# A change to a kernel

A Trainium2 kernel in Tile for eight cores. Each change is traced through the code before it is run; then its result is given, and at the end why.

## The inputs

From the reference program:

~~~python
D_MODEL = 1024
BATCH = 1
SEQ = 512
DEPTH = 1
D_MIX = D_MODEL
D_A = D_MIX // 2
A_GROUPS = 4
A_DH = D_A // A_GROUPS
A_CHUNK = 128
D_B = D_MIX - D_A
B_HEADS = 8
B_DH = D_B // B_HEADS
B_BLOCK = 256
B_TOPK = 3
B_QCHUNK = 64
D_IN_PROJ = 2 * D_A + 3 * D_B
D_PLE = 256
N_GROUPS = 4
EXP_PER_GROUP = 8
N_EXPERTS = N_GROUPS * EXP_PER_GROUP
D_FF_EXP = 256
TOP_K_EXP = 2
MOE_TCHUNK = 2048
EPS = 1e-6
NEG = -1e30
kernel_name = "hymba_gmlp_moba_hiermoe_block"
_drawn_inputs = setup_float32
def setup_float32(seed: int = 0) -> dict:
    key = jax.random.key(0)
    ks = jax.random.split(key, 24)
    f = jnp.float32
    nrm = lambda k, shape, s: jax.random.normal(k, shape, f) * s
    gain = lambda k, shape: 1.0 + 0.05 * jax.random.normal(k, shape, f)
    L = DEPTH
    return {
        "x": jax.random.normal(ks[0], (BATCH, SEQ, D_MODEL), f),
        "p": jax.random.normal(ks[1], (DEPTH, BATCH, SEQ, D_PLE), f),
        "g_mix": gain(ks[2], (L, D_MODEL)),
        "w_in": nrm(ks[3], (L, D_MODEL, D_IN_PROJ), D_MODEL ** -0.5),
        "g_v_a": gain(ks[4], (L, D_A)),
        "w_s": nrm(ks[5], (L, A_GROUPS, A_CHUNK, A_CHUNK), A_CHUNK ** -0.5),
        "b_s": 1.0 + 0.1 * jax.random.normal(ks[6], (L, A_GROUPS, A_CHUNK), f),
        "g_q": gain(ks[7], (L, B_DH)),
        "g_k": gain(ks[8], (L, B_DH)),
        "g_out_a": gain(ks[9], (L, D_A)),
        "g_out_b": gain(ks[10], (L, D_B)),
        "w_out": nrm(ks[11], (L, D_MIX, D_MODEL), D_MIX ** -0.5),
        "g_ffn": gain(ks[12], (L, D_MODEL)),
        "w_group": nrm(ks[13], (L, D_MODEL, N_GROUPS), D_MODEL ** -0.5),
        "w_expert": nrm(ks[14], (L, D_MODEL, N_EXPERTS), D_MODEL ** -0.5),
        "w_gate_e": nrm(ks[15], (L, N_EXPERTS, D_MODEL, D_FF_EXP), D_MODEL ** -0.5),
        "w_up_e": nrm(ks[16], (L, N_EXPERTS, D_MODEL, D_FF_EXP), D_MODEL ** -0.5),
        "w_down_e": nrm(ks[17], (L, N_EXPERTS, D_FF_EXP, D_MODEL), D_FF_EXP ** -0.5),
        "g_ple": gain(ks[18], (L, D_MODEL)),
        "w_ple": nrm(ks[19], (L, D_PLE, D_MODEL), D_PLE ** -0.5),
        "w_ple_gate": nrm(ks[20], (L, D_MODEL, D_MODEL), D_MODEL ** -0.5),
    }
def setup_float32(seed=0):
    import zlib
    import numpy as np
    out = dict(_drawn_inputs(seed))
    spreads = {}
    factors = {'g_ple': 8.0}
    for name, (base, spread) in spreads.items():
        noise = np.random.default_rng([zlib.crc32(name.encode()), seed]).standard_normal(out[name].shape)
        drawn = base * np.exp(spread * noise) if base else spread * noise
        out[name] = __import__('jax').numpy.asarray(drawn.astype(out[name].dtype))
    for name, factor in factors.items():
        out[name] = (out[name] * factor).astype(out[name].dtype)
    return out
def setup_inputs():
    return {k: jnp.asarray(v).astype(jnp.bfloat16) for k, v in setup_float32(0).items()}
~~~

## The kernel

This version passes the check below. Parts that the changes do not touch are left out, as marked.

~~~python
import concourse.bass as bass
from concourse import mybir
from concourse.masks import make_identity
# ... lines 4 to 9 stand in the diff
ALL = ("core_a", "core_b", "hbm")
GRP = ("core_a", "core_b")
RG = [list(range(8))]
EPS = 1e-6
NEG = -1e30
def input_shard_spec():
    return {
        "p": (None, None, ALL, None),
# ... lines 18 to 26 stand in the diff
    V, A, G, T, S = nc.vector, nc.scalar, nc.gpsimd, nc.tensor, nc.sync
# ... lines 28 to 34 stand in the diff
            if tag is None:
                return sb.tile(shape, dt, name=name)
            return sb.tile(shape, dt, name=name, tag=tag, bufs=bufs)
# ... lines 38 to 44 stand in the diff
                T.matmul(wmb[:], lhsT=ones[:], rhs=ones[:].unsqueeze(1).to_broadcast([128, 4, 128]), start=True, stop=True)
        ones = st([128, 128], BF, "ones")
        V.memset(ones[:], 1.0)
        g_raw = st([8, 128], BF, "g_raw")
        A.dma_start(out=g_raw[:], in_=ins["g_mix"][0].rearrange("(k p) -> k p", p=128))
        x_sb = st([128, 4, 1024], BF, "x_sb", "x8")
        xv = ins["x"][0].rearrange("(n p) d -> p n d", p=128)
        for j in range(4):
            S.dma_start(out=x_sb[:, j], in_=xv[:, j])
        w = st([128, 8, 384], BF, "w")
        W = ins["w_in"][0].rearrange("(k p) c -> p k c", p=128)
        own = pid * 64
        S.dma_start(out=w[:, :, 0:64], in_=W[:, :, bass.ds(own, 64)])
        S.dma_start(out=w[:, :, 64:192], in_=W[:, :, bass.ds(512 + (pid // 2) * 128, 128)])
        for i in range(3):
            S.dma_start(out=w[:, :, 192 + i * 64:256 + i * 64], in_=W[:, :, bass.ds(1024 + 512 * i + own, 64)])
        idn = st([128, 128], BF, "idn")
        make_identity(nc, idn[:])
        r_raw = st([32, 128], BF, "r_raw")
        V.memset(r_raw[:], 0.0)
        ws_raw = st([128, 128], BF, "ws_raw")
        gv_b = st([128, 64], BF, "gv_b")
        G.dma_start(out=r_raw[24:25, 0:64], in_=ins["g_q"][0:1])
        G.dma_start(out=r_raw[25:26, 0:64], in_=ins["g_k"][0:1])
        G.dma_start(out=r_raw[26:27], in_=ins["b_s"][0])
        G.dma_start(out=ws_raw[:], in_=ins["w_s"][0, 0])
        G.dma_start(out=gv_b[:], in_=ins["g_v_a"][0:1].to_broadcast([128, 64]))
        cmask = st([128, 128], BF, "cmask")
        V.memset(cmask[:], 0.0)
        G.affine_select(out=cmask[:], in_=cmask[:], compare_op=ALU.is_ge, fill=NEG, base=0,
                        pattern=[[-1, 128]], channel_multiplier=1)
        G.dma_start(out=r_raw[0:8], in_=ins["g_ffn"][0].rearrange("(k p) -> k p", p=128))
        G.dma_start(out=r_raw[8:16], in_=ins["g_ple"][0].rearrange("(k p) -> k p", p=128))
        G.dma_start(out=r_raw[16:24, 0:64], in_=ins["g_out_a"][0].rearrange("(k p) -> k p", p=64))
        G.dma_start(out=r_raw[16:24, 64:128], in_=ins["g_out_b"][0].rearrange("(k p) -> k p", p=64))
        epst = st([128, 1], F32, "epst")
        V.memset(epst[:], EPS)
        hones = st([128, 128], BF, "hones")
        V.memset(hones[:], 0.0)
        V.memset(hones[0:64, 0:64], 1.0)
        V.memset(hones[64:128, 64:128], 1.0)
# ... lines 86 to 93 stand in the diff
        S.dma_start(out=xo_raw[:], in_=ins["x"][0, bass.ds(own, 64)])
        wo = st([128, 8, 1024], BF, "wo")
        S.dma_start(out=wo[0:64], in_=ins["w_out"][0, 0:512].rearrange("(r p) d -> p r d", p=64))
        S.dma_start(out=wo[64:128], in_=ins["w_out"][0, 512:1024].rearrange("(r p) d -> p r d", p=64))
        wr = st([128, 8, 36], BF, "wr")
        S.dma_start(out=wr[:, :, 0:32], in_=ins["w_expert"][0].rearrange("(k p) e -> p k e", p=128))
        S.dma_start(out=wr[:, :, 32:36], in_=ins["w_group"][0].rearrange("(k p) e -> p k e", p=128))
        p_sb = st([64, 256], BF, "p_sb")
        S.dma_start(out=p_sb[:], in_=ins["p"][0, 0])
        wp = st([128, 2, 1024], BF, "wp")
        S.dma_start(out=wp[:], in_=ins["w_ple"][0].rearrange("(k p) d -> p k d", p=128))
        wg = st([128, 4, 8, 256], BF, "wg")
        wu = st([128, 4, 8, 256], BF, "wu")
        wd = st([128, 4, 2, 1024], BF, "wd")
        wpg = st([128, 8, 1024], BF, "wpg")
        slots = {"g": (wg, "w_gate_e"), "u": (wu, "w_up_e"), "d": (wd, "w_down_e")}
        def load_w(names, gate=None):
            for nm in names.split():
                if nm[0] == "p":
                    h = int(nm[1])
                    dst = wpg[:, 4 * h:4 * h + 4]
                    src = ins["w_ple_gate"][0, 512 * h:512 * h + 512].rearrange("(k p) d -> p k d", p=128)
# ... lines 116 to 122 stand in the diff
        load_w("g0 u0 d0 g1 u1")
        A.preload_act_table_set("natural_log_exp_and_others")
        warm(5)
        t = pt("gt")
        T.transpose(t[:, 0:8], g_raw[:], idn[0:8, 0:8])
        gmx = st([128, 8], F32, "gmx")
        V.tensor_copy(gmx[:], t[:, 0:8])
        xT = st([128, 8, 512], BF, "xT", "xT8")
        junk = st([128, 1024], BF, "junk", "junk")
        ssx = st([128, 4], F32, "ssx")
        for j in range(4):
            t = pt("xt")
            for k in range(8):
                T.transpose(t[:, k * 128:(k + 1) * 128], x_sb[:, j, k * 128:(k + 1) * 128], idn[:])
            V.tensor_tensor(xT[:, :, j * 128:(j + 1) * 128], t[:].rearrange("p (k q) -> p k q", k=8),
                            gmx[:].unsqueeze(2).to_broadcast([128, 8, 128]), op=ALU.mult)
            A.activation(junk[:], x_sb[:, j], AF.Square, accum_out=ssx[:, j:j + 1])
            warm(1)
        rsx = st([128, 4], F32, "rsx")
        lnx = st([128, 4], F32, "lnx")
        A.activation(lnx[:], ssx[:], AF.Ln, bias=epst[:, 0:1], scale=1.0 / 1024)
        A.activation(rsx[:], lnx[:], AF.Exp, scale=-0.5)
        A.preload_act_table(AF.Gelu_apprx_tanh)
        ga = st([128, 4, 192], BF, "ga")
        qkv = st([128, 4, 3, 64], BF, "qkv")
        for i in range(4):
            a = pm("pa")
            for k in range(8):
                T.matmul(a[:, 0:192], lhsT=xT[:, k, i * 128:(i + 1) * 128], rhs=w[:, k, 0:192], start=k == 0, stop=k == 7)
            A.activation(ga[:, i], a[:, 0:192], AF.Gelu_apprx_tanh, scale=rsx[:, i:i + 1])
        A.preload_act_table_set("natural_log_exp_and_others")
        ssqk = st([128, 4, 2], F32, "ssqk")
        sqk = st([128, 4, 128], BF, "sqk")
        for i in range(4):
            a = pm("pb")
            for k in range(8):
                T.matmul(a[:, 0:192], lhsT=xT[:, k, i * 128:(i + 1) * 128], rhs=w[:, k, 192:384], start=k == 0, stop=k == 7)
            A.activation(sqk[:, i], a[:, 0:128], AF.Square, scale=rsx[:, i:i + 1])
            V.reduce_sum(ssqk[:, i], sqk[:, i].rearrange("p (a b) -> p a b", a=2), axis=AX)
            V.tensor_scalar(qkv[:, i].rearrange("p a b -> p (a b)"), a[:, 0:192], rsx[:, i:i + 1], None, op0=ALU.mult)
        lnq = st([128, 8], F32, "lnq")
        rsqk = st([128, 4, 2], F32, "rsqk")
        A.activation(lnq[:], ssqk[:].rearrange("p i a -> p (i a)"), AF.Ln, bias=epst[:, 0:1], scale=1.0 / 64)
        A.activation(rsqk[:].rearrange("p i a -> p (i a)"), lnq[:], AF.Exp, scale=-0.5)
        qn = st([128, 4, 2, 64], BF, "qn")
        V.tensor_tensor(qn[:], qkv[:, :, 0:2], rsqk[:].unsqueeze(3).to_broadcast([128, 4, 2, 64]), op=ALU.mult)
        t = pt("gt2")
        T.transpose(t[:, 0:32], r_raw[:], idn[0:32, 0:32])
        gT = st([128, 32], F32, "gT")
        V.tensor_copy(gT[:], t[:, 0:32])
        gqk = st([64, 1], F32, "gqk")
        V.scalar_tensor_tensor(out=gqk[:], in0=gT[0:64, 24:25], scalar=0.125, in1=gT[0:64, 25:26], op0=ALU.mult, op1=ALU.mult)
        wst = st([128, 128], BF, "wst")
        G.affine_select(out=ws_raw[:], in_=ws_raw[:], compare_op=ALU.is_ge, fill=0.0, base=0,
                        pattern=[[-1, 128]], channel_multiplier=1)
        t = pt("wt")
        T.transpose(t[:, 0:128], ws_raw[:], idn[:])
        V.tensor_copy(wst[:], t[:, 0:128])
        gav = ga[:, :, 64:192]
        sqv = st([128, 4, 128], BF, "sqv")
        V.tensor_tensor(sqv[:], gav, gav, op=ALU.mult)
        ssv = st([128, 4], F32, "ssv")
        V.reduce_sum(ssv[:], sqv[:], axis=AX)
        rsv = st([128, 4], F32, "rsv")
        lnv = st([128, 4], F32, "lnv")
        A.activation(lnv[:], ssv[:], AF.Ln, bias=epst[:, 0:1], scale=1.0 / 128)
        A.activation(rsv[:], lnv[:], AF.Exp, scale=-0.5)
        warm(4)
        tk = pt("tk")
        tq = pt("tq")
        for a, tt in ((1, tk), (0, tq)):
            for i in range(4):
                T.transpose(tt[0:64, i * 128:(i + 1) * 128], qn[:, i, a], idn[:])
        qT = st([64, 512], BF, "qT")
        kT = st([64, 512], BF, "kT")
        A.activation(kT[:], tk[0:64, 0:512], AF.Copy)
        V.tensor_scalar(qT[:], tq[0:64, 0:512], gqk[:, 0:1], None, op0=ALU.mult)
        warm(2)
        nmx = st([128, 4], F32, "nmx")
        rsum = st([128, 4], F32, "rsum")
# ... lines 203 to 205 left out
        for i in (3, 2, 1, 0):
            n = (i + 1) * 128
            s = sc[i] = pm("sc")
            T.matmul(s[:, 0:n], lhsT=qT[:, i * 128:n], rhs=kT[:, 0:n], start=True, stop=False)
            T.matmul(s[:, i * 128:n], lhsT=idn[:], rhs=cmask[:], start=False, stop=True)
            V.tensor_reduce(nmx[:, i:i + 1], s[:, 0:n], axis=AX, op=ALU.max, negate=True)
            pr[i] = st([128, n], BF, "pr%d" % i)
            A.activation(pr[i][:], s[:, 0:n], AF.Exp, bias=nmx[:, i:i + 1], accum_out=rsum[:, i:i + 1])
            V.reciprocal(rinv[:, i:i + 1], rsum[:, i:i + 1])
            V.tensor_scalar(pr[i][:], pr[i][:], rinv[:, i:i + 1], None, op0=ALU.mult)
        vn = st([128, 4, 64], BF, "vn")
        for i in range(4):
            V.scalar_tensor_tensor(out=vn[:, i], in0=ga[:, i, bass.ds(64 + vhalf, 64)], scalar=rsv[:, i:i + 1], in1=gv_b[:], op0=ALU.mult, op1=ALU.mult)
        mx = pm("mx")
        T.matmul(mx[:, 0:256], lhsT=wst[:], rhs=vn[:].rearrange("p i b -> p (i b)"), start=True, stop=True)
        ya = st([128, 4, 64], BF, "ya")
        V.scalar_tensor_tensor(out=ya[:], in0=mx[:, 0:256].rearrange("p (i b) -> p i b", i=4), scalar=gT[:, 26:27], in1=ga[:, :, 0:64], op0=ALU.add, op1=ALU.mult)
        warm(4)
        yT = st([128, 512], BF, "yT", "yT")
        o = pm("o")
# ... lines 226 to 229 left out
        def pv(i):
            for b in range(i + 1):
                T.matmul(o[64:128, i * 128:(i + 1) * 128], lhsT=qkv[:, b, 2], rhs=prT[i][:, b * 128:(b + 1) * 128], start=b == 0, stop=b == i)
        tp = pt("tp")
        for i in (3, 2):
            for b in range(i + 1):
                T.transpose(tp[:, (3 - i) * 512 + b * 128:(3 - i) * 512 + (b + 1) * 128], pr[i][:, b * 128:(b + 1) * 128], idn[:])
            n = (i + 1) * 128
            if i == 3:
                V.tensor_copy(prT3[:], tp[:, 0:n])
            else:
                A.activation(prT2[:], tp[:, 512:512 + n], AF.Copy)
        ty = pt("ty")
        for i in range(4):
            T.transpose(ty[0:64, i * 128:(i + 1) * 128], ya[:, i], idn[:])
        A.activation(yT[0:64], ty[0:64, 0:512], AF.Copy)
        pv(3)
        tp = pt("tp1")
        for i in (1, 0):
            for b in range(i + 1):
                T.transpose(tp[:, (1 - i) * 256 + b * 128:(1 - i) * 256 + (b + 1) * 128], pr[i][:, b * 128:(b + 1) * 128], idn[:])
        V.tensor_copy(prT10[:], tp[:, 0:384])
        pv(2)
        A.activation(yT[64:128, 256:512], o[64:128, 256:512], AF.Copy)
        pv(1)
        pv(0)
        V.tensor_copy(yT[64:128, 0:256], o[64:128, 0:256])
        yr = st([128, 8, 64], BF, "yr")
        with tc.collective(replica_groups=RG, shared_outs=[yr[:]], sems=1) as cc:
            (rv,) = cc.sems
            inc = cc.remote_dma_broadcast_einops(yr[:], yT[:], remote_sem=rv, rearrange="R p (S t) -> S p R t")
            cc.wait_inc(rv, inc, acquire=[yr[:]])
        def bk(g):
            return g.unsqueeze(2).to_broadcast([128, 8, 64])
        def bt(r):
            return r.unsqueeze(1).to_broadcast([128, 8, 64])
        def colsum_rsqrt(s, n, name):
            ln = st([128, 64], F32, name + "l")
            rs = st([128, 64], F32, name + "r")
            A.activation(ln[:], s[:, 0:64], AF.Ln, bias=epst[:, 0:1], scale=1.0 / n)
            A.activation(rs[:], ln[:], AF.Exp, scale=-0.5)
            return rs
        t = pt("xot")
        for k in range(8):
            T.transpose(t[:, k * 64:(k + 1) * 64], xo_raw[:, k * 128:(k + 1) * 128], idn[0:64, 0:64])
        xo = st([128, 8, 64], BF, "xo")
        V.tensor_copy(xo[:].rearrange("p k t -> p (k t)"), t[:, 0:512])
        tpp = pt("tpp")
        for k in range(2):
            T.transpose(tpp[:, k * 64:(k + 1) * 64], p_sb[:, k * 128:(k + 1) * 128], idn[0:64, 0:64])
        pTs = st([128, 2, 64], BF, "pTs")
        V.tensor_copy(pTs[:].rearrange("p k t -> p (k t)"), tpp[:, 0:128])
        pp = pm("pp")
        for m in range(8):
            for k in range(2):
                T.matmul(pp[:, m * 64:(m + 1) * 64], lhsT=wp[:, k, m * 128:(m + 1) * 128], rhs=pTs[:, k], start=k == 0, stop=k == 1)
        ple = st([128, 8, 64], BF, "ple")
        A.activation(ple[:].rearrange("p m t -> p (m t)"), pp[:], AF.Copy)
        wrf = st([128, 8, 36], F32, "wrf")
        V.tensor_tensor(wrf[:], wr[:], gT[:, 0:8].unsqueeze(2).to_broadcast([128, 8, 36]), op=ALU.mult)
        warm(6)
        ysq = st([128, 8, 64], BF, "ysq", "sq")
        V.tensor_tensor(ysq[:], yr[:], yr[:], op=ALU.mult)
        s = pm("cs")
        for k in range(8):
            T.matmul(s[:, 0:64], lhsT=hones[:], rhs=ysq[:, k], start=k == 0, stop=k == 7)
        rsy = colsum_rsqrt(s, 512, "rsy")
        yg = st([128, 8, 64], F32, "yg")
        V.tensor_tensor(yg[:], yr[:], bk(gT[:, 16:24]), op=ALU.mult)
        yn = st([128, 8, 64], BF, "yn")
        V.tensor_tensor(yn[:], yg[:], bt(rsy[:]), op=ALU.mult)
        load_w("d1 g2 u2 d2", yr[0:1, 0, 0:1])
        warm(5)
        h = st([128, 8, 64], F32, "h")
        hg = st([128, 8, 64], BF, "hg")
        hsq = st([128, 8, 64], BF, "hsq", "sq")
        ph = [pm("pha"), pm("phb")]
        for hh in range(2):
            m4 = slice(4 * hh, 4 * hh + 4)
            for m in range(4):
                for r in range(8):
                    T.matmul(ph[hh][:, m * 64:(m + 1) * 64], lhsT=wo[:, r, (4 * hh + m) * 128:(4 * hh + m + 1) * 128], rhs=yn[:, r], start=r == 0, stop=r == 7)
            V.tensor_tensor(h[:, m4], ph[hh][:, 0:256].rearrange("p (m t) -> p m t", m=4), xo[:, m4], op=ALU.add)
# ... lines 313 to 320 stand in the diff
                T.transpose(th[0:64, (k % 4) * 128:(k % 4 + 1) * 128], hg[:, k], idn[:])
            if hh:
                V.tensor_copy(snd[:, 512:1024], th[0:64, 0:512])
            else:
                A.activation(snd[:, 0:512], th[0:64, 0:512], AF.Copy)
        for k in range(8):
            T.matmul(pl[0:64, 0:36], lhsT=h[:, k], rhs=wrf[:, k], start=k == 0, stop=k == 7)
        for k in range(8):
            T.matmul(ph2[0:64, 0:1], lhsT=hsq[:, k], rhs=ones[:, 0:1], start=k == 0, stop=k == 7)
        hx = st([128, 4, 1024], BF, "hx", "x8")
        with tc.collective(replica_groups=RG, shared_outs=[hx[:]], sems=1) as cc:
            (rv,) = cc.sems
            inc = cc.remote_dma_broadcast_einops(hx[:], snd[:], remote_sem=rv, repeat="R (j p) f -> S (R p) j f", sizes={"j": 4})
            cc.wait_inc(rv, inc, acquire=[hx[:]])
        lnh = st([64, 1], F32, "lnh")
# ... lines 336 to 342 stand in the diff
        gm = st([64, 8], F32, "gm")
        gi = st([64, 8], U32, "gi")
        V.max(gm[:], lg[:, 32:40])
        ngm = st([64, 1], F32, "ngm")
        V.tensor_scalar(ngm[:], gm[:, 0:1], -1.0, None, op0=ALU.mult)
        gex = st([64, 4], F32, "gex")
        gsum = st([64, 1], F32, "gsum")
        A.activation(gex[:], lg[:, 32:36], AF.Exp, bias=ngm[:, 0:1], accum_out=gsum[:])
        V.max_index(gi[:], gm[:], lg[:, 32:40])
        gif = st([64, 1], F32, "gif")
        V.tensor_copy(gif[:], gi[:, 0:1])
        pen = st([64, 4], F32, "pen")
        V.tensor_scalar(pen[:], iota32[:, 0:4], gif[:, 0:1], NEG, op0=ALU.not_equal, op1=ALU.mult)
        em = st([64, 4, 8], F32, "em")
        V.tensor_tensor(em[:], lg[:, 0:32].rearrange("p (g e) -> p g e", g=4), pen[:].unsqueeze(2).to_broadcast([64, 4, 8]), op=ALU.add)
        e8 = st([64, 8], F32, "e8")
        ei = st([64, 8], U32, "ei")
        emf = em[:].rearrange("p g e -> p (g e)")
        V.max(e8[:], emf)
        dl = st([64, 1], F32, "dl")
        V.tensor_tensor(dl[:], e8[:, 1:2], e8[:, 0:1], op=ALU.subtract)
        ex = st([64, 1], F32, "ex")
        A.activation(ex[:], dl[:], AF.Exp)
        A.preload_act_table(AF.Silu)
        V.max_index(ei[:], e8[:], emf)
        eif = st([64, 2], F32, "eif")
        V.tensor_copy(eif[:], ei[:, 0:2])
        den = st([64, 1], F32, "den")
        V.scalar_tensor_tensor(out=den[:], in0=ex[:], scalar=1.0, in1=gsum[:], op0=ALU.add, op1=ALU.mult)
        cw = st([64, 2], F32, "cw")
        V.reciprocal(cw[:, 0:1], den[:])
        V.tensor_tensor(cw[:, 1:2], cw[:, 0:1], ex[:], op=ALU.mult)
        c1 = st([64, 32], F32, "c1")
        c2 = st([64, 32], F32, "c2")
        cmb = st([64, 33], BF, "cmb")
        V.tensor_copy(cmb[:, 32:33], rsh[:])
        V.tensor_scalar(c1[:], iota32[:], eif[:, 0:1], cw[:, 0:1], op0=ALU.is_equal, op1=ALU.mult)
        V.tensor_scalar(c2[:], iota32[:], eif[:, 1:2], cw[:, 1:2], op0=ALU.is_equal, op1=ALU.mult)
        V.tensor_tensor(cmb[:, 0:32], c1[:], c2[:], op=ALU.add)
        cx = st([128, 4, 33], BF, "cx")
        with tc.collective(replica_groups=RG, shared_outs=[cx[:]], sems=1) as cc:
            (rv,) = cc.sems
            inc = cc.remote_dma_broadcast_einops(cx[:], cmb[:], remote_sem=rv, repeat="R (j p) f -> S (R p) j f", sizes={"j": 4})
            cc.wait_inc(rv, inc, acquire=[cx[:]])
        load_w("g3 u3 d3 p0 p1", cx[0:1, 0, 0:1])
# ... lines 388 to 508 stand in the diff
        recs = [rec[:, a:a + n].rearrange("p m t2 t -> p (m t2 t)").rearrange("p (R f) -> p R f", R=8) for a, n in pieces]
        mo = st([128, 8, 512], BF, "mo", "mo", 1)
        mos = [mo[:, a:a + n].rearrange("p m f -> p (m f)").rearrange("p (S m t) -> p S m t", S=8, m=n) for a, n in pieces]
        with tc.collective(replica_groups=RG, shared_outs=[r for r in recs], sems=3) as cc:
            incs = []
# ... lines 514 to 521 stand in the diff
                cc.wait_inc(cc.sems[i], incs[i], acquire=[recs[i]])
        h2 = st([128, 8, 64], F32, "h2")
        qsq = st([128, 8, 64], BF, "qsq", "sq")
        hp = st([128, 8, 64], BF, "hp")
        s = pm("cs")
        pg = [pm("pga"), pm("pgb")]
        warm(3)
        for i, (a, n) in enumerate(pieces):
            mm = slice(a, a + n)
            pr2 = pm("pr2")
            for r in range(8):
                T.matmul(pr2[:, 0:n * 64], lhsT=idn[:], rhs=recs[i][:, r], start=r == 0, stop=r == 7)
            V.tensor_tensor(h2[:, mm], pr2[:, 0:n * 64].rearrange("p (m t) -> p m t", m=n), h[:, mm], op=ALU.add)
            A.activation(qsq[:, mm], h2[:, mm], AF.Square)
            V.tensor_tensor(hp[:, mm], h2[:, mm], gT[:, 8 + a:8 + a + n].unsqueeze(2).to_broadcast([128, n, 64]), op=ALU.mult)
            for k in range(a, a + n):
                T.matmul(s[:, 0:64], lhsT=ones[:], rhs=qsq[:, k], start=k == 0, stop=k == 7)
            if i == 1:
                continue
            k0, k1 = (0, 4) if i == 0 else (4, 8)
            for m in range(8):
                for k in range(k0, k1):
                    T.matmul(pg[i // 2][:, m * 64:(m + 1) * 64], lhsT=wpg[:, k, m * 128:(m + 1) * 128], rhs=hp[:, k], start=k == k0, stop=k == k1 - 1)
        rsp = colsum_rsqrt(s, 1024, "rsp")
        A.preload_act_table(AF.Sigmoid)
        zl = st([128, 8, 64], F32, "zl")
        V.tensor_copy(zl[:].rearrange("p m t -> p (m t)"), pg[0][:])
        z = st([128, 8, 64], F32, "z")
        sg = st([128, 8, 64], BF, "sg")
        oT = st([128, 8, 64], BF, "oT")
        fin = [st([64, 512], BF, "fin%d" % i) for i in range(2)]
        fxt = st([128, 2, 4, 512], BF, "fxt", "x8")
        fx = [fxt[:, 0], fxt[:, 1]]
        ov = outs[0][0].rearrange("(P j) d -> P j d", j=4)
        with tc.collective(replica_groups=RG, shared_outs=fx, sems=2) as cc:
            incs = []
            for hh in range(2):
                m4 = slice(4 * hh, 4 * hh + 4)
                rb = rsp[:].unsqueeze(1).to_broadcast([128, 4, 64])
                V.tensor_tensor(z[:, m4], pg[1][:, 256 * hh:256 * hh + 256].rearrange("p (m t) -> p m t", m=4), zl[:, m4], op=ALU.add)
                V.tensor_tensor(z[:, m4], z[:, m4], rb, op=ALU.mult)
                A.activation(sg[:, m4], z[:, m4], AF.Sigmoid)
                V.tensor_tensor(sg[:, m4], sg[:, m4], ple[:, m4], op=ALU.mult)
                V.tensor_tensor(oT[:, m4].rearrange("p m (j q) -> p m q j", j=4), sg[:, m4].rearrange("p m (q j) -> p m q j", j=4), h2[:, m4].rearrange("p m (q j) -> p m q j", j=4), op=ALU.add)
                to = pt("to")
                for m in range(4):
                    T.transpose(to[0:64, m * 128:(m + 1) * 128], oT[:, 4 * hh + m], idn[:])
                if hh:
                    A.activation(fin[hh][:], to[0:64, 0:512], AF.Copy)
                else:
                    V.tensor_copy(fin[hh][:], to[0:64, 0:512])
                incs.append(cc.remote_dma_broadcast_einops(fx[hh], fin[hh][:], remote_sem=cc.sems[hh], repeat="R (j p) f -> S (R p) j f", sizes={"j": 4}))
            for hh in range(2):
                cc.wait_inc(cc.sems[hh], incs[hh], acquire=[fx[hh]])
        for hh in range(2):
            (S if hh else A).dma_start(out=ov[:, :, 512 * hh:512 * hh + 512], in_=fx[hh])
~~~

## The check

Each version is built for the chip and then run in the instruction-level simulator with its race detector on. The run must end, and the outputs must be finite and agree with the reference within bounds. A version can fail by a data race, a semaphore race, a deadlock, NaN or inf, wrong values, a read of memory that it has not written, or a refusal by the build. The simulator fills memory that was never written with NaN and refuses most reads of bytes that still belong to an earlier tile. Tile gives a tile its slot at its first write; tiles of one tag take their slots in the order in which the code first writes them, while other ready work may be reordered; a deadlock over slots is found when the kernel is built.

## Change 1, to the kernel above

~~~diff
--- before.py
+++ after.py
@@ -4,6 +4,7 @@
 BF = mybir.dt.bfloat16
 F32 = mybir.dt.float32
 U32 = mybir.dt.uint32
+I32 = mybir.dt.int32
 AF = mybir.ActivationFunctionType
 ALU = mybir.AluOpType
 AX = mybir.AxisListType.X
@@ -18,9 +19,6 @@
         "g_v_a": (None, ALL),
         "w_s": (None, GRP, None, None),
         "b_s": (None, GRP, None),
-        "w_gate_e": (None, ALL, None, None),
-        "w_up_e": (None, ALL, None, None),
-        "w_down_e": (None, ALL, None, None),
     }
 def kernel(tc, ins, outs):
     nc = tc.nc
@@ -28,7 +26,6 @@
     pid = S.partition_id()
     pidv = V.partition_id()
     vhalf = (pidv % 2) * 64
-    eoff = pidv * 4
     order = tc.manual_schedule(engines={mybir.EngineType.PE, mybir.EngineType.Activation})
     with tc.sbuf_pool(name="sb", bufs=1) as sb, tc.psum_pool(name="ps", bufs=1) as ps, order:
         def st(shape, dt, name, tag=None, bufs=1):
@@ -38,7 +35,11 @@
         def pt(name):
             return ps.tile([128, 1024], BF, name=name, tag="t", bufs=2)
         def pm(name):
-            return ps.tile([128, 512], F32, name=name, tag="m", bufs=5)
+            bank[0] = (bank[0] + 1) % 5
+            return ps.tile([128, 512], F32, name=name, tag="m%d" % bank[0], bufs=1)
+        def ptf(name):
+            return ps.tile([128, 512], F32, name=name, tag="t", bufs=2)
+        bank = [0]
         wmb = ps.tile([128, 512], F32, name="wmb", tag="wm", bufs=1)
         def warm(n):
             for _ in range(n):
@@ -86,8 +87,12 @@
         ltri = st([128, 128], BF, "ltri")
         G.affine_select(out=ltri[:], in_=ones[:], compare_op=ALU.is_gt, fill=0.0, base=0,
                         pattern=[[1, 128]], channel_multiplier=-1)
-        iota1 = st([128, 128], BF, "iota1")
-        G.iota(iota1[:], pattern=[[1, 128]], base=1, channel_multiplier=0, allow_small_or_imprecise_dtypes=True)
+        zer = st([128, 128], BF, "zer")
+        G.memset(zer[:], 0.0)
+        yTp = st([128, 8, 384], BF, "yTp")
+        G.memset(yTp[:], 0.0)
+        iota1 = st([128, 256], BF, "iota1")
+        G.iota(iota1[:], pattern=[[1, 256]], base=1, channel_multiplier=0, allow_small_or_imprecise_dtypes=True)
         iota32 = st([64, 32], F32, "iota32")
         G.iota(iota32[:], pattern=[[1, 32]], base=0, channel_multiplier=0, allow_small_or_imprecise_dtypes=True)
         xo_raw = st([64, 1024], BF, "xo_raw")
@@ -116,7 +121,7 @@
                 else:
                     t, key = slots[nm[0]]
                     dst = t[:, int(nm[1])]
-                    src = ins[key][0, int(nm[1])].rearrange("(k p) f -> p k f", p=128)
+                    src = ins[key][0, bass.ds(pid + 8 * int(nm[1]), 1)].rearrange("o (k p) f -> p (o k) f", p=128)
                 if gate is not None:
                     G.tensor_copy(dst[0:1, 0, 0:1], gate)
                 S.dma_start(out=dst, in_=src)
@@ -313,8 +318,8 @@
             V.tensor_tensor(hg[:, m4], h[:, m4], gT[:, 4 * hh:4 * hh + 4].unsqueeze(2).to_broadcast([128, 4, 64]), op=ALU.mult)
             A.activation(hsq[:, m4], h[:, m4], AF.Square)
         snd = st([64, 1024], BF, "snd")
-        pl = pm("pl")
-        ph2 = pm("hs")
+        pl = ptf("pl")
+        ph2 = ptf("hs")
         for hh in range(2):
             th = pt("th")
             for k in range(4 * hh, 4 * hh + 4):
@@ -336,7 +341,11 @@
         rsh = st([64, 1], F32, "rsh")
         A.activation(lnh[:], ph2[0:64, 0:1], AF.Ln, bias=epst[0:64, 0:1], scale=1.0 / 1024)
         A.activation(rsh[:], lnh[:], AF.Exp, scale=-0.5)
-        warm(8)
+        bank[0] = 4
+        G0, G1, GU, Y0, Y1 = (pm(n) for n in ("G0", "G1", "GU", "Y0", "Y1"))
+        for bk_ in (G0, G1, GU, Y0, Y1):
+            T.matmul(bk_[:], lhsT=zer[:], rhs=ones[:].unsqueeze(1).to_broadcast([128, 4, 128]), start=True, stop=True)
+        warm(3)
         lg = st([64, 40], F32, "lg")
         V.memset(lg[:], NEG)
         V.tensor_scalar(lg[:, 0:36], pl[0:64, 0:36], rsh[:, 0:1], None, op0=ALU.mult)
@@ -388,121 +397,171 @@
         macc = st([128, 8, 512], BF, "macc", "xT8")
         G.memset(macc[:], 0.0)
         co = st([128, 4, 5], F32, "co")
-        V.tensor_copy(co[:, :, 0:4], cx[:, :, bass.ds(eoff, 4)])
+        V.tensor_copy(co[:, :, 0:4].unsqueeze(3), cx[:, :, 0:32].rearrange("p j (g e) -> p j g e", e=8)[:, :, :, bass.ds(pidv, 1)])
         V.tensor_copy(co[:, :, 4:5], cx[:, :, 32:33])
         mk = st([128, 4, 4], BF, "mk")
         V.tensor_scalar(mk[:], co[:, :, 0:4], 0.0, None, op0=ALU.is_gt)
-        pk = pm("pk")
+        pk = ptf("pk")
         pkv = pk[:, 0:16].rearrange("p (j e) -> p j e", j=4)
         T.matmul(pk[:, 0:16], lhsT=ltri[:], rhs=mk[:].rearrange("p j e -> p (j e)"), start=True, stop=False)
         for j in range(3):
             T.matmul(pkv[:, j + 1:4], lhsT=ones[:], rhs=mk[:, j:j + 1].to_broadcast([128, 3 - j, 4]), start=False, stop=j == 2)
         rk = st([128, 16], F32, "rk")
         V.scalar_tensor_tensor(out=rk[:], in0=pk[:, 0:16], scalar=1.0, in1=mk[:].rearrange("p j e -> p (j e)"), op0=ALU.add, op1=ALU.mult)
-        pn = pm("pn")
+        pn = ptf("pn")
         for j in range(4):
             T.matmul(pn[:, 0:4], lhsT=ones[:], rhs=mk[:, j], start=j == 0, stop=j == 3)
+        cnt = st([1, 4], F32, "cnt")
+        V.tensor_copy(cnt[:], pn[0:1, 0:4])
+        nf = st([1, 8], F32, "nf")
+        V.tensor_scalar(nf[:, 0:4], cnt[:], 64.0, 128.0, op0=ALU.max, op1=ALU.min)
+        ni = st([1, 8], I32, "ni")
+        V.tensor_copy(ni[:, 0:4], nf[:, 0:4])
+        _, width = nc.values_load_multi_w_load_instructions(ni[0:1, 0:4], engines=[mybir.EngineType.PE], min_val=64, max_val=128)
+        regs = []
+        for e in range(4):
+            r = T.shape_register(e)
+            T.move_shape([r], [[(1, width[e])]])
+            regs.append(r)
         P = st([128, 4, 4, 128], BF, "P")
-        Q = st([128, 4, 4, 128], BF, "Q")
-        def onehots(e):
+        for e in range(4):
             for j in range(4):
-                V.tensor_scalar(P[:, e, j], iota1[:], rk[:, j * 4 + e:j * 4 + e + 1], co[:, j, 4:5], op0=ALU.is_equal, op1=ALU.mult)
-        def onehots_c(e):
+                V.tensor_scalar(P[:, e, j], iota1[:, 0:128], rk[:, j * 4 + e:j * 4 + e + 1], co[:, j, 4:5], op0=ALU.is_equal, op1=ALU.mult)
+            if e:
+                continue
+            off = st([128, 4], F32, "off")
+            V.memset(off[:, 0:1], 0.0)
+            V.tensor_copy(off[:, 1:2], pn[:, 0:1])
+            V.tensor_tensor(off[:, 2:3], off[:, 1:2], pn[:, 1:2], op=ALU.add)
+            V.tensor_tensor(off[:, 3:4], off[:, 2:3], pn[:, 2:3], op=ALU.add)
+            pks = st([128, 4, 4], F32, "pks")
+            V.tensor_tensor(pks[:], rk[:].rearrange("p (j e) -> p j e", j=4), off[:].unsqueeze(1).to_broadcast([128, 4, 4]), op=ALU.add)
+            V.tensor_tensor(pks[:], pks[:], mk[:], op=ALU.mult)
+            prk = st([128, 4], F32, "prk")
+            V.reduce_sum(prk[:], pks[:], axis=AX)
+            cw1 = st([128, 4], F32, "cw1")
+            V.reduce_sum(cw1[:], co[:, :, 0:4], axis=AX)
+            Q = st([128, 4, 256], BF, "Q")
             for j in range(4):
-                V.tensor_scalar(Q[:, e, j], iota1[:], rk[:, j * 4 + e:j * 4 + e + 1], co[:, j, e:e + 1], op0=ALU.is_equal, op1=ALU.mult)
+                G.tensor_scalar(Q[:, j], iota1[:], prk[:, j:j + 1], cw1[:, j:j + 1], op0=ALU.is_equal, op1=ALU.mult)
+            V.tensor_scalar(ni[:, 4:7], off[0:1, 1:4], 256.0, None, op0=ALU.min)
+            _, start = nc.values_load_multi_w_load_instructions(ni[0:1, 4:7], engines=[mybir.EngineType.DVE, mybir.EngineType.Activation], min_val=0, max_val=256)
+            tot = st([1, 8], F32, "tot")
+            V.tensor_reduce(tot[:, 0:1], cnt[:], axis=AX, op=ALU.max)
+            V.reduce_sum(tot[:, 1:2], cnt[:], axis=AX)
+            V.tensor_scalar(tot[:, 2:3], tot[:, 0:1], 128.0, None, op0=ALU.is_gt)
+            V.tensor_scalar(tot[:, 3:4], tot[:, 1:2], 256.0, None, op0=ALU.is_gt)
+            V.tensor_tensor(tot[:, 2:3], tot[:, 2:3], tot[:, 3:4], op=ALU.max)
+            for i in range(4):
+                V.tensor_scalar(tot[:, 4 + i:5 + i], tot[:, 0:1], 128.0 * i, None, op0=ALU.is_gt)
+            V.reduce_sum(tot[:, 3:4], tot[:, 4:8], axis=AX)
+            V.tensor_tensor(ni[:, 7:8], tot[:, 2:3], tot[:, 3:4], op=ALU.mult)
         def gather(e):
             xe = st([128, 8, 128], BF, "xe", "xe", 2)
-            for hh in range(2):
-                g = pm("g")
+            for hh, g in enumerate((G0, G1)):
                 for m in range(4):
                     mm = hh * 4 + m
                     for j in range(4):
-                        T.matmul(g[:, m * 128:(m + 1) * 128], lhsT=hx[:, j, mm * 128:(mm + 1) * 128], rhs=P[:, e, j], start=j == 0, stop=j == 3)
+                        T.matmul(g[:, m * 128:(m + 1) * 128].shape_from_register(regs[e]), lhsT=hx[:, j, mm * 128:(mm + 1) * 128], rhs=P[:, e, j].shape_from_register(regs[e]), start=j == 0, stop=j == 3)
                 if hh:
                     A.activation(xe[:, 4:8].rearrange("p m s -> p (m s)"), g[:], AF.Copy)
                 else:
                     V.tensor_copy(xe[:, 0:4].rearrange("p m s -> p (m s)"), g[:])
             return xe
-        def scat(e, out):
-            tsc = pt("tsc")
-            for j in range(4):
-                T.transpose(tsc[:, j * 128:(j + 1) * 128], Q[:, e, j], idn[:])
-            V.tensor_copy(out.rearrange("p (R j q) -> p j R q", R=8, j=4), tsc[:, 0:512].rearrange("p (j R q) -> p j R q", j=4, R=8))
         def gate_up(e, xe):
-            gu = pm("gu")
             for m, wt in enumerate((wg, wg, wu, wu)):
                 f = (m % 2) * 128
                 for k in range(8):
-                    T.matmul(gu[:, m * 128:(m + 1) * 128], lhsT=wt[:, e, k, f:f + 128], rhs=xe[:, k], start=k == 0, stop=k == 7)
+                    T.matmul(GU[:, m * 128:(m + 1) * 128].shape_from_register(regs[e]), lhsT=wt[:, e, k, f:f + 128], rhs=xe[:, k].shape_from_register(regs[e]), start=k == 0, stop=k == 7)
             sl = st([128, 256], BF, "sl", "sl", 2)
-            A.activation(sl[:], gu[:, 0:256], AF.Silu)
+            A.activation(sl[:], GU[:, 0:256], AF.Silu)
             aT = st([128, 2, 128], BF, "aT", "aT", 2)
-            V.tensor_tensor(aT[:].rearrange("p f s -> p (f s)"), gu[:, 256:512], sl[:], op=ALU.mult)
+            V.tensor_tensor(aT[:].rearrange("p f s -> p (f s)"), GU[:, 256:512], sl[:], op=ALU.mult)
             return aT
-        def down(e, aT, out):
-            for hh in range(2):
-                d = pm("d")
-                for f in range(2):
-                    T.matmul(d[:], lhsT=aT[:, f], rhs=wd[:, e, f, hh * 512:(hh + 1) * 512], start=f == 0, stop=f == 1)
+        def down(e, aT):
+            o_ = start[e - 1] if e else 0
+            for hh, y in enumerate((Y0, Y1)):
+                for m in range(4):
+                    for f in range(2):
+                        mm = hh * 4 + m
+                        T.matmul(y[:, m * 128:(m + 1) * 128].shape_from_register(regs[e]), lhsT=wd[:, e, f, mm * 128:(mm + 1) * 128], rhs=aT[:, f].shape_from_register(regs[e]), start=f == 0, stop=f == 1)
+                yv = y[:].rearrange("p (m s) -> p m s", m=4)
                 if hh:
-                    A.activation(out[:, 512:1024], d[:], AF.Copy)
+                    A.activation(yTp[:, 4:8, bass.ds(o_, 128)], yv, AF.Copy)
                 else:
-                    V.tensor_copy(out[:, 0:512], d[:])
-        Sc = st([128, 4, 512], BF, "Sc")
-        ye = st([128, 4, 1024], BF, "ye")
+                    V.tensor_copy(yTp[:, 0:4, bass.ds(o_, 128)], yv)
+        Sc = st([128, 2, 512], BF, "Sc")
+        ye = st([128, 2, 1024], BF, "ye")
         xe, aT = {}, {}
-        onehots(0)
-        onehots(1)
         xe[0] = gather(0)
-        onehots_c(0)
-        onehots(2)
         xe[1] = gather(1)
-        cnt = st([1, 4], F32, "cnt")
-        V.tensor_copy(cnt[:], pn[0:1, 0:4])
-        cmx = st([1, 1], F32, "cmx")
-        V.tensor_reduce(cmx[:], cnt[:], axis=AX, op=ALU.max)
-        th3 = st([1, 3], F32, "th3")
-        for i in range(3):
-            V.tensor_scalar(th3[:, i:i + 1], cmx[:], 128.0 * (i + 1), None, op0=ALU.is_gt)
-        npf = st([1, 1], F32, "npf")
-        V.reduce_sum(npf[:], th3[:], axis=AX)
-        npi = st([1, 1], mybir.dt.int32, "npi")
-        V.tensor_copy(npi[:], npf[:])
-        npass = nc.values_load(npi[0:1, 0:1], min_val=0, max_val=3)
-        scat(0, Sc[:, 0])
-        onehots_c(1)
-        onehots(3)
         aT[0] = gate_up(0, xe[0])
         xe[2] = gather(2)
-        scat(1, Sc[:, 1])
-        onehots_c(2)
+        npass = nc.values_load(ni[0:1, 7:8], min_val=0, max_val=4)
         aT[1] = gate_up(1, xe[1])
-        down(0, aT[0], ye[:, 0])
+        down(0, aT[0])
         xe[3] = gather(3)
-        scat(2, Sc[:, 2])
-        onehots_c(3)
         aT[2] = gate_up(2, xe[2])
-        down(1, aT[1], ye[:, 1])
-        scat(3, Sc[:, 3])
+        down(1, aT[1])
         aT[3] = gate_up(3, xe[3])
-        down(2, aT[2], ye[:, 2])
-        down(3, aT[3], ye[:, 3])
+        down(2, aT[2])
+        tsc = pt("tsc")
+        for b in range(2):
+            for j in range(4):
+                T.transpose(tsc[:, b * 512 + j * 128:b * 512 + (j + 1) * 128], Q[:, j, b * 128:(b + 1) * 128], idn[:])
+            V.tensor_copy(Sc[:, b].rearrange("p (R j q) -> p j R q", R=8, j=4), tsc[:, b * 512:b * 512 + 512].rearrange("p (j R q) -> p j R q", j=4, R=8))
+        down(3, aT[3])
+        for b in range(2):
+            tye = pt("tye")
+            for m in range(8):
+                T.transpose(tye[:, m * 128:(m + 1) * 128], yTp[:, m, b * 128:(b + 1) * 128], idn[:])
+            if b:
+                A.activation(ye[:, b], tye[:], AF.Copy)
+            else:
+                V.tensor_copy(ye[:, b], tye[:])
         with tc.If(npass > 0):
-            with tc.For_i(0, npass, 1):
-                V.tensor_scalar(rk[:], rk[:], -128.0, None, op0=ALU.add)
-                for e in range(4):
-                    onehots(e)
-                    onehots_c(e)
-                    xo_ = gather(e)
+            V.memset(Sc[:], 0.0)
+            with tc.For_i(0, 4, 1) as e:
+                rke = st([128, 4], F32, "rke")
+                V.tensor_copy(rke[:].unsqueeze(2), rk[:].rearrange("p (j e) -> p j e", j=4)[:, :, bass.ds(e, 1)])
+                coe = st([128, 4], F32, "coe")
+                V.tensor_copy(coe[:].unsqueeze(2), co[:, :, bass.ds(e, 1)])
+                with tc.For_i(0, npass, 1):
+                    Px = P[:, 0]
+                    Qx = P[:, 1]
+                    for j in range(4):
+                        V.tensor_scalar(Px[:, j], iota1[:, 0:128], rke[:, j:j + 1], co[:, j, 4:5], op0=ALU.is_equal, op1=ALU.mult)
+                        V.tensor_scalar(Qx[:, j], iota1[:, 0:128], rke[:, j:j + 1], coe[:, j:j + 1], op0=ALU.is_equal, op1=ALU.mult)
+                    V.tensor_scalar(rke[:], rke[:], -128.0, None, op0=ALU.add)
+                    xx = st([128, 8, 128], BF, "xx", "xe", 2)
+                    for mm in range(8):
+                        g = (G0, G1)[mm // 4]
+                        for j in range(4):
+                            T.matmul(g[:, (mm % 4) * 128:(mm % 4 + 1) * 128], lhsT=hx[:, j, mm * 128:(mm + 1) * 128], rhs=Px[:, j], start=j == 0, stop=j == 3)
+                        if mm % 4 == 3:
+                            V.tensor_copy(xx[:, mm - 3:mm + 1].rearrange("p m s -> p (m s)"), g[:])
+                    tx = pt("tx")
+                    for j in range(4):
+                        T.transpose(tx[:, j * 128:(j + 1) * 128], Qx[:, j], idn[:])
                     Sx = st([128, 512], BF, "Sx", "yT")
-                    scat(e, Sx[:])
-                    ao = gate_up(e, xo_)
+                    V.tensor_copy(Sx[:].rearrange("p (R j q) -> p j R q", R=8, j=4), tx[:, 0:512].rearrange("p (j R q) -> p j R q", j=4, R=8))
+                    for m, wt in enumerate((wg, wg, wu, wu)):
+                        f = (m % 2) * 128
+                        for k in range(8):
+                            T.matmul(GU[:, m * 128:(m + 1) * 128], lhsT=wt[:, bass.ds(e, 1), k, f:f + 128], rhs=xx[:, k], start=k == 0, stop=k == 7)
+                    sx = st([128, 256], BF, "sx", "sl", 2)
+                    A.activation(sx[:], GU[:, 0:256], AF.Silu)
+                    ax = st([128, 2, 128], BF, "ax", "aT", 2)
+                    V.tensor_tensor(ax[:].rearrange("p f s -> p (f s)"), GU[:, 256:512], sx[:], op=ALU.mult)
                     yx = st([128, 1024], BF, "yx", "junk")
-                    down(e, ao, yx[:])
+                    for hh, y in enumerate((Y0, Y1)):
+                        for f in range(2):
+                            T.matmul(y[:], lhsT=ax[:, f], rhs=wd[:, bass.ds(e, 1), f, hh * 512:(hh + 1) * 512], start=f == 0, stop=f == 1)
+                        V.tensor_copy(yx[:, hh * 512:(hh + 1) * 512], y[:])
                     for m in range(8):
-                        q = pm("qx")
-                        T.matmul(q[:], lhsT=yx[:, m * 128:(m + 1) * 128], rhs=Sx[:], start=True, stop=True)
-                        V.tensor_tensor(macc[:, m], q[:], macc[:, m], op=ALU.add)
+                        g = (G0, G1)[m % 2]
+                        T.matmul(g[:], lhsT=yx[:, m * 128:(m + 1) * 128], rhs=Sx[:], start=True, stop=True)
+                        V.tensor_tensor(macc[:, m], g[:], macc[:, m], op=ALU.add)
         A.preload_act_table_set("natural_log_exp_and_others")
         pieces = ((0, 4), (4, 2), (6, 2))
         rec = st([128, 8, 8, 64], BF, "rec")
@@ -514,8 +573,8 @@
             for i, (a, n) in enumerate(pieces):
                 for m in range(n):
                     q = pm("q")
-                    for e in range(4):
-                        T.matmul(q[:], lhsT=ye[:, e, (a + m) * 128:(a + m + 1) * 128], rhs=Sc[:, e], start=e == 0, stop=e == 3)
+                    for b in range(2):
+                        T.matmul(q[:], lhsT=ye[:, b, (a + m) * 128:(a + m + 1) * 128], rhs=Sc[:, b], start=b == 0, stop=b == 1)
                     V.tensor_tensor(mos[i][:, :, m], q[:].rearrange("p (S t) -> p S t", S=8), macc[:, a + m].rearrange("p (S t) -> p S t", S=8), op=ALU.add)
                 incs.append(cc.remote_dma_broadcast_einops(recs[i], mos[i].rearrange("p S m t -> p S (m t)"), remote_sem=cc.sems[i], rearrange="R p S f -> S p R f"))
             for i in range(3):
~~~

### Trace

1. The hunks in order.
- `I32` is named.
- The three expert weights lose their `ALL` shards and `eoff` goes.
- `pm` changes from tag "m" with `bufs=5` to five tags `m0`..`m4` with `bufs=1`, picked by `bank`. `ptf` puts F32 tiles on tag "t".
- `zer` and `yTp` are added, and `iota1` grows to 256.
- `load_w` takes expert `pid + 8*slot` from the full tensors.
- `pl` and `ph2` move to tag "t".
- `bank[0] = 4`, then `G0, G1, GU, Y0, Y1` are held and written once from `zer`.
- `co` gathers strided columns. PE gets runtime widths, `Q` is packed to 256, and `yTp` is written at runtime offsets.
- The overflow path is rewritten, with `Sc` and `ye` halved.
- The final `q` loop sums over 2 blocks.

2. Do the weights and the combine columns name the same experts? Slot g loads `bass.ds(pid + 8 * int(nm[1]), 1)`. The combine copy views 32 columns as `(g e)` with e=8 and takes `bass.ds(pidv, 1)`, which is column 8g+pid. For core 3, slot 2, both give 19. The view `p (o k) f` is [128,8,256] for gate and up and [128,2,1024] for down, matching the destinations. `pid` is a Sync value used by `S.dma_start`, and `pidv` a Vector value used by `V.tensor_copy`. This agrees.

3. Can tag "t" (2 slots) lock with four kinds of tile on it? A slot is taken at first write, not at the call. `pl` and `ph2` are called early, but the writes run `th`(0), `th`(1), `pl`, `ph2`. Each `th` ends with its copy into `snd`, so `pl` and `ph2` get the slots afterwards. `ph2` ends at the `lnh` read and `pl` at the `lg` write. Then come `pk` (ends at `rk`) and `pn` (ends at the `off` sums and `cnt`), then `tsc`, `tye`, `tye`. None of those reads needs a later "t" tile. [128,512] F32 and [128,1024] BF are both 2 KiB. This closes.

4. PSUM total: 2 for "t", 5 for `m0`..`m4`, 1 for "wm", making 8 banks of 2 KiB. It fits exactly.

5. Runtime widths: `max 64, min 128` bounds them, so the first 64 columns at least are always written. Columns beyond the width hold the zeros from the `zer` matmuls or an earlier expert's finite values. `P` has no match past the count, and the packed `Q` none past the total, so that stale data meets zero weight. `yTp` is memset, and the largest end is 256+128=384, its exact width. `down` runs e=0..3, so each later start overwrites the tail of its predecessor; the Vector half and the Activation half are separate columns. Counts above 128 or a total above 256 give `npass > 0`, where `Sc` is zeroed and everything goes through `macc`. This closes.

6. Operand placement: the new GpSimd operations touch SBUF only (`zer`, `yTp`, `iota1`, `Q`). The Trainium skill's PSUM page bars GpSimd from PSUM, and none of these reads it. The matmuls write PSUM, and `pn[0:1]` is read by Vector. Legal.

7. Space: `Q` 4096→2048, `Sc` 4096→2048, `ye` 8192→4096 bytes; added are `yTp` 6144, `zer` 256, `iota1` 256, and small tiles. The sum shrinks.

8. The `m` tags are now fixed at the call: `bank[0] = (bank[0] + 1) % 5`. Running it from 0:
- `pa` ×4: 1,2,3,4. `pb` ×4: 0,1,2,3.
- `sc` ×4: 4,0,1,2. `mx`: 3. `o`: 4, which is the bank of `sc[3]`, read by its max and Exp before `o` is needed.
- `pp`: 0. `cs`: 1. `pha`, `phb`: 2,3.

Lines 203–205 and 226–229 are left out; `bank[0] = 4` resets the count afterwards in any case. Each earlier tile ends before its successor's first write, as far as printed. Then `G0`..`Y1` take 0,1,2,3,4, and their predecessors `pp`, `cs`, `pha`, `phb` and `o` are all read before the router. This much closes.

9. The final part continues from `bank[0]` = 4. Eight `q` tiles (4+2+2) take 0,1,2,3,4,0,1,2. The held tiles end with the `If` block, and each `q` ends at its own add into `mos`. No lock there.

10. The next calls: `s = pm("cs")` takes 3, `pg = [pm("pga"), pm("pgb")]` take 4 and 0. Inside `for i, (a, n) in enumerate(pieces)` there are three trips, each with `pr2 = pm("pr2")`: i=0 takes 1, i=1 takes 2, i=2 takes 3. The third `pr2` has tag `m3`, the tag of `cs`, with one buffer. Is `cs` finished by then?

11. Trip i=0 writes `cs` for the first time with `T.matmul(s[:, 0:64], lhsT=ones[:], rhs=qsq[:, k], start=k == 0, stop=k == 7)`, k=0..3, so `cs` owns `m3`. Trip i=1 adds k=4,5. Trip i=2 is to add k=6,7. The reader is `rsp = colsum_rsqrt(s, 1024, "rsp")` after the loop. So `cs` can be released only after k=7 and that `Ln`.

12. In trip i=2 the first `T.matmul(pr2[:, 0:n * 64], ...)` needs the slot of `m3`, so it needs the release of `cs`. The release needs the matmuls on `qsq[:, 6]` and `qsq[:, 7]`. These need `A.activation(qsq[:, mm], h2[:, mm], AF.Square)`, whose `h2[:, 6:8]` is computed from this same `pr2`. The circle is complete by data and by the order in which the tiles of tag `m3` take its slot, so no reordering opens it. PE order is also fixed by `manual_schedule`.

13. Could the period differ? Six `pm` calls (`cs`, `pga`, `pgb`, three `pr2`) against a modulus of 5 always make the sixth equal the first, whatever value the counter had before. Nothing printed between them resets `bank`. Under the old `tag="m", bufs=5`, the third `pr2` could take the slot freed by the first `pr2`; with single-buffer tags that choice is gone.

14. Remaining: the overflow path takes no new `pm` tile and `tx` uses "t", so no further slot cycle shows there.

15. Weighing: routing, packing, widths and space close. The cycle between `cs` and the third `pr2` on tag `m3` holds on every schedule and precedes any simulated run, since a slot deadlock is found when the kernel is built. The forecast is a deadlock.

Verdict before the run: it deadlocks (chance of passing: 4 in 100).

### Result

The version deadlocked.

~~~text
concourse.bass_interp.DeadlockException: Deadlock detected!
Tile pr2_1544 (needed by I-1545, InstMatmult from kernel.py::592) is waiting for a slot of tag 'm3' of pool 'ps' (bufs=1); all of that tag's slots are held by cs_1476.
If the tiles on a line above must be live at the same time, raise bufs= for their tag or give some of them another tag.
Core 0, ins I-1546, InstMatmult from kernel.py::592 deadlocked waiting for instruction I-1545, InstMatmult from kernel.py::592 to start in instruction I-1546
Core 0, ins I-1547, InstMatmult from kernel.py::592 deadlocked waiting for instruction I-1546, InstMatmult from kernel.py::592 to start in instruction I-1547
Core 0, ins I-1553, InstTensorTensor from kernel.py::593 deadlocked waiting for instruction I-1552, InstMatmult from kernel.py::592 to complete in instruction I-1553
Core 0, ins I-1554, InstActivation from kernel.py::594 deadlocked waiting for instruction I-1553, InstTensorTensor from kernel.py::593 to complete in instruction I-1554
Core 0, ins I-1555, InstTensorTensor from kernel.py::595 deadlocked waiting for instruction I-1553, InstTenso
~~~

## Trying a fix

Steps 10 to 12 found this: the third `pr2`, the message's `pr2_1544`, waits for the one slot of tag 'm3', held by `cs_1476`. `ptf` takes the transient `pr2` out of the rotation of `pm` and gives it tag "t", which is idle between `tye` and `to`.

~~~diff
--- before.py
+++ after.py
@@ -588,5 +588,5 @@
         for i, (a, n) in enumerate(pieces):
             mm = slice(a, a + n)
-            pr2 = pm("pr2")
+            pr2 = ptf("pr2")
             for r in range(8):
                 T.matmul(pr2[:, 0:n * 64], lhsT=idn[:], rhs=recs[i][:, r], start=r == 0, stop=r == 7)
~~~

`cs`, `pga` and `pgb` keep `m3`, `m4` and `m0` to themselves. The three `pr2` share the two slots of "t"; each is free after its own `h2` addition, so the third needs only the first and `to` comes later. PSUM stays at 8 banks. The risk left is a fault that the deadlock hid, in the runtime widths, the offsets into `yTp` or the overflow loop; a pass is likelier. Chance of passing: 82 in 100.

The patched version passed the check.

The run confirms that moving `pr2` to tag "t" opens the cycle. The patched version was not run on a chip. The patch cures the fault for the check and keeps every part of the change. "idle between `tye` and `to`" is false: `tx` in the `If` block is on that tag. `bank[0] = 0` before the third trip would also reuse `m1`; that was not run.

## Why change 1 failed

The rule, from the code and the message: six tiles go through five single-slot tags while the first is still live, so the sixth meets the first. Before the change, tag "m" with `bufs=5` protected these lines. At the third `pr2` only `cs` and `pga` had to keep their slots, since `pgb` is first written after it, so three of the five slots served the `pr2` tiles, and none of them had to wait for `cs`.

On a chip. The build stops while the instructions are being ordered, so no program exists and nothing reaches a chip.

The trace in hindsight. The forecast was right and for the right cause; steps 10 to 12 decided it. Recounted, these hold: the bank runs of steps 8 to 10, the eight PSUM banks, the byte changes of step 7, and expert 19 in step 2. Step 8 leaned on left-out lines for the tiles before the router, and said so; `bank[0] = 4` makes the deciding count independent of them. The failing result settles the slot cycle only. The lines for widths and packing stand unchanged in the patched version, which passed the check; no message shows whether the overflow path was entered.

To carry over. When one pool tag with several buffers is split into single-buffer tags picked by a counter, run the counter through the code that follows, with its loops unrolled. Where a tag comes round again before the last use of the tile that holds it, check that this last use does not wait, by data or by engine order, for the new tile.
